# A change to a kernel

A Trainium2 kernel in raw Bass. Each change is traced through the code before it is run; then its result is given, and at the end why.

## The inputs

From the reference program:

~~~python
D_MODEL = 1024
BATCH = 1
SEQ = 256
DEPTH = 1
A_HEADS = 8
A_HEAD_DIM = 64
A_WIDTH = A_HEADS * A_HEAD_DIM
MOBA_BLOCK = 256
MOBA_TOPK = 3
MOBA_QCHUNK = 128
M_HEADS = 4
M_HEAD_DIM = 128
M_WIDTH = M_HEADS * M_HEAD_DIM
M_CONV = 4
M_CHUNK = 64
N_EXPERTS = 32
TOP_K = 4
D_FF = 1024
SWIGLU_LIMIT = 7.0
SWIGLU_ALPHA = 1.702
MOE_BLOCK = 256
ROPE_THETA = 10000.0
EPS = 1e-6
NEG = -1e30
IN_SIZES = (A_WIDTH, A_WIDTH, A_WIDTH, M_WIDTH, M_WIDTH, M_WIDTH, M_WIDTH, M_HEADS, M_HEADS, D_MODEL, D_MODEL)
IN_SPLITS = tuple(sum(IN_SIZES[:i + 1]) for i in range(len(IN_SIZES) - 1))
IN_COLS = sum(IN_SIZES)
kernel_name = 'hybrid_moba_mlstm_moe_block'
_drawn_inputs = setup_inputs
def setup_inputs(seed: int = 0) -> dict:
    key = jax.random.key(seed)
    ks = jax.random.split(key, 18)
    f32 = jnp.float32
    L = DEPTH
    def nrm(k, shape, scale):
        return jax.random.normal(k, shape, f32) * scale
    return {
        'x': nrm(ks[0], (BATCH, SEQ, D_MODEL), 1.0),
        'norm_mix_w': 1.0 + nrm(ks[1], (L, D_MODEL), 0.02),
        'w_in': nrm(ks[2], (L, D_MODEL, IN_COLS), D_MODEL ** -0.5),
        'm_conv_w': nrm(ks[3], (L, M_CONV, 2 * M_WIDTH), M_CONV ** -0.5),
        'm_conv_b': nrm(ks[4], (L, 2 * M_WIDTH), 0.01),
        'm_gate_bias': jnp.concatenate([nrm(ks[5], (L, M_HEADS), 0.1),
                                        3.0 + 3.0 * jax.random.uniform(ks[6], (L, M_HEADS), f32)], axis=-1),
        'm_head_norm_w': 1.0 + nrm(ks[7], (L, M_WIDTH), 0.02),
        'w_branch': nrm(ks[8], (L, A_WIDTH + M_WIDTH, D_MODEL), A_WIDTH ** -0.5),
        'w_out': nrm(ks[9], (L, D_MODEL, D_MODEL), D_MODEL ** -0.5),
        'norm_ffn_w': 1.0 + nrm(ks[10], (L, D_MODEL), 0.02),
        'w_router': nrm(ks[11], (L, D_MODEL, N_EXPERTS), D_MODEL ** -0.5),
        'b_router': nrm(ks[12], (L, N_EXPERTS), 0.01),
        'w_mlp1': nrm(ks[13], (L, N_EXPERTS, D_MODEL, 2 * D_FF), D_MODEL ** -0.5),
        'b_mlp1': nrm(ks[14], (L, N_EXPERTS, 2 * D_FF), 0.01),
        'w_mlp2': nrm(ks[15], (L, N_EXPERTS, D_FF, D_MODEL), D_FF ** -0.5),
        'b_mlp2': nrm(ks[16], (L, N_EXPERTS, D_MODEL), 0.01),
        'norm_final_w': 1.0 + nrm(ks[17], (D_MODEL,), 0.02),
    }
def setup_inputs(seed=0):
    import zlib
    import numpy as np
    out = dict(_drawn_inputs(seed))
    spreads = {}
    factors = {'m_conv_b': 3.531,
     'm_head_norm_w': 2.82,
     'b_mlp1': 8.0,
     'b_mlp2': 8.0,
     'norm_final_w': 2.869}
    for name, (base, spread) in spreads.items():
        noise = np.random.default_rng([zlib.crc32(name.encode()), seed]).standard_normal(out[name].shape)
        drawn = base * np.exp(spread * noise) if base else spread * noise
        out[name] = __import__('jax').numpy.asarray(drawn.astype(out[name].dtype))
    for name, factor in factors.items():
        out[name] = (out[name] * factor).astype(out[name].dtype)
    return out
~~~

## The kernel

This version passes the check below. Parts that the changes do not touch are left out, as marked.

~~~python
from contextlib import ExitStack
import numpy as np
import concourse.bass as bass
from concourse import mybir
F32 = mybir.dt.float32
F32R = mybir.dt.float32r
BF16 = mybir.dt.bfloat16
I32 = mybir.dt.int32
ALU = mybir.AluOpType
ACT = mybir.ActivationFunctionType
AX = mybir.AxisListType.X
P = 128
S = 256
TT = S // P
D = 1024
KB = D // P
AH, ADH = 8, 64
# ... lines 18 to 21 left out
E = 32
TOPK = 4
FF = 1024
C = 64
NR = S // C
# ... lines 27 to 29 left out
PIECES = 3
EPS = 1e-6
NEG = -1e30
N = 512
# ... lines 34 to 38 left out
SLOT = 2 * FF
EARLY = 1
RING = 12
HALF = SLOT // N
# ... lines 43 to 54 left out
ROWS = 4
# ... lines 56 to 60 left out
K_ID, K_LOWER, K_ONES, K_IOTA, K_ROW, K_FOLD = 0, 128, 256, 384, 640, 674
K_COS, K_SIN, K_MASK, K_MASKT, K_SEL, K_END = 706, 834, 898, 1026, 1154, 1666
# ... lines 63 to 103 left out
def build(nc, x, norm_mix_w, w_in, m_conv_w, m_conv_b, m_gate_bias, m_head_norm_w, w_branch, w_out,
          norm_ffn_w, w_router, b_router, w_mlp1, b_mlp1, w_mlp2, b_mlp2, norm_final_w, table, out):
    with ExitStack() as ctx:
# ... lines 107 to 113 left out
        cst = sb("cst", [P, K_END])
# ... lines 115 to 191 left out
        lg = sb("lg", [P, TT, 5, E])
        wfc = sb("wfc", [P, 2, ROWS])
        gate3 = nc.alloc_sbuf_tensor_at("gate_pieces", [P, TT, E + 1, PIECES], BF16, offset=lg_at)
        gate_rest = nc.alloc_sbuf_tensor_at("gate_rest", [P, TT, E + 1], F32, offset=lg_at + 512)
        mx8 = sb("mx8", [P, TT, 16])
        pos = sb("pos", [P, TT, E + 1])
        gate = sb("gate", [P, TT, E + 1])
        cnt = sb("cnt", [1, 5, E])
        first_item = sb("first_item", [1, E + 1], I32)
        item_expert = sb("item_expert", [1, ITEMS + 1], I32)
        item_sum = sb("item_sum", [1, ITEMS + 1])
        b1p = sb("b1p", [PIECES * E, 2 * FF], BF16)
        row_of = sb("row_of", [PIECES * E, C], BF16)
# ... lines 205 to 220 left out
        xgT = moe[:, 0:N].rearrange("p (j g s) -> p j g s", j=4, g=2)
        xg = moe[:, N:2 * N]
# ... lines 223 to 229 left out
        B = [ctx.enter_context(nc.psum_tensor(f"bank{i}", [P, N], F32)) for i in range(8)]
# ... lines 231 to 265 left out
        logits_done, router = sem("logits_done"), sem("router")
        rexp = sem("router_exp")
# ... lines 268 to 272 left out
        row_ready, biased = sem("bias_row_ready"), sem("biased")
        onehot, gath, xg_out, xg_turned, xg_ready = (sem("onehot"), sem("gathered"), sem("xg_out"), sem("xg_turned"),
                                                      sem("xg_ready"))
# ... lines 276 to 281 left out
        rope_step, router_step = sem("rope_step"), sem("router_step")
        count_step = sem("count_step")
# ... lines 284 to 286 left out
        ident = cst[:, K_ID:K_ID + P]
# ... lines 288 to 306 left out
        def _(sp):
            for t in range(TT):
                sp.dma_start(xs[:, t, :], x[0, t * P:(t + 1) * P, :]).then_inc(s_x, 16)
            sp.dma_start(cst[:, K_ID:K_ID + P], table[:, K_ID:K_ID + P]).then_inc(s_ident, 16)
            for u in range(Q_BRANCH):
                if u == 3:
                    sp.dma_start(cst[:, K_ID + P:K_END], table[:, K_ID + P:K_END]).then_inc(s_cst, 16)
                if u == 5:
                    sp.dma_start(wr[:, :, :], w_router[0].rearrange("(k p) n -> p k n", p=P)).then_inc(s_wr, 16)
                    sp.dma_start(brt[:, :], b_router[0:1, :].broadcast_to([P, E])).then_inc(s_wr, 16)
                if u == MIX_RING:
                    sp.dma_start(wfc[:, :, :], norm_ffn_w[0].rearrange("(g q j) -> q g j", g=2, j=ROWS)).then_inc(s_wfc, 16)
# ... lines 319 to 321 left out
                src = w_in2[k0:k0 + HALF * P, c:c + N].rearrange("(k p) n -> p k n", p=P)
                sp.dma_start(raw(u), src).then_inc(landed[slot_of(u)], 16)
# ... lines 324 to 326 left out
            for j in range(4):
                n, br = j // 2, 1 - j % 2
                sp.wait_ge(slots_used, Q_BRANCH + j - MIX_RING + 1)
                src = w_branch2[br * 4 * P:(br + 1) * 4 * P, n * N:(n + 1) * N].rearrange("(k p) n -> p k n", p=P)
                sp.dma_start(raw(Q_BRANCH + j), src).then_inc(landed[slot_of(Q_BRANCH + j)], 16)
            for j in range(4):
                n, half = j // 2, j % 2
# ... lines 334 to 337 left out
                src = w_out2[half * 4 * P:(half + 1) * 4 * P, n * N:(n + 1) * N].rearrange("(k p) n -> p k n", p=P)
                sp.dma_start(raw(Q_OUT + j), src).then_inc(landed[slot_of(Q_OUT + j)], 16)
            def load(e, i, place, pieces=1):
                if i < 4:
                    g, half = i // 2, i % 2
                    src = w_mlp1[0, e, g * N:(g + 1) * N, :].rearrange("(p s) n -> p (s n)", s=ROWS)
                    src = src[:, half * 2 * SLOT:(half + 1) * 2 * SLOT]
                else:
                    src = w_mlp2[0, e].rearrange("(p s) n -> p (s n)", s=2 * ROWS)[:, (i - 4) * 2 * SLOT:(i - 3) * 2 * SLOT]
# ... lines 347 to 352 left out
                elif pieces == 2:
                    at = [0, SLOT, SLOT + FF, 2 * SLOT] if i in half_landed else [0, SLOT, 2 * SLOT]
                    for a, b, done in zip(at, at[1:], (place_landed[place], piece_landed[i], half_landed.get(i))):
                        sp.dma_start(places[place].rearrange("p a n -> p (a n)")[:, a:b], src[:, a:b]).then_inc(done, 16)
                elif place is None:
                    sp.dma_start(once[:, :, :].rearrange("p a n -> p (a n)"), src).then_inc(once_landed, 16)
                else:
                    sp.dma_start(places[place].rearrange("p a n -> p (a n)"), src).then_inc(place_landed[place], 16)
            def wait_freed(after, i):
                sp.wait_ge(slots_used, after * PER_EXPERT + (Q_MOE - PER_EXPERT + 2 * i + 2))
            def load_quad(e, g, place):
                if g < 2:
                    src = w_mlp1[0, e, g * N:(g + 1) * N, :].rearrange("(p s) n -> p (s n)", s=ROWS)
                else:
                    src = w_mlp2[0, e].rearrange("(p s) n -> p (s n)", s=2 * ROWS)
                sp.dma_start(quads[place].rearrange("p a n -> p (a n)"), src).then_inc(place_landed[place], 16)
            sp.wait_ge(p_turned, AH)
            load(0, 0, 0)
            def load_half(e, i, place, k):
                if i < 4:
                    src = w_mlp1[0, e, i // 2 * N:(i // 2 + 1) * N, :].rearrange("(p s) n -> p (s n)", s=ROWS)
                    at = (i % 2 * 2 + k) * SLOT
                else:
                    src, at = w_mlp2[0, e].rearrange("(p s) n -> p (s n)", s=2 * ROWS), ((i - 4) * 2 + k) * SLOT
                sp.dma_start(places[place][:, k, :], src[:, at:at + SLOT]).then_inc(place_landed[place], 16)
# ... lines 378 to 463 left out
        def _(act):
# ... lines 465 to 477 left out
            def take(name, outs, func=ACT.Copy):
                n = SLICES.index(name)
                act.wait_ge(slots_used, 2 * n + 2)
                for j in range(2):
                    src = B[2 * (n % 2) + j][:, :]
                    dst = outs(j)
                    if len(dst.shape) == 3:
                        src = src.rearrange("p (a b) -> p a b", a=dst.shape[1])
                    nc.scalar.activation(dst, src, func).then_inc(taken[name], 1)
            def split(*units):
                for u in units:
# ... lines 489 to 492 left out
                    nc.scalar.activation(hi_flat(u), ring[:, slot_of(u), :], ACT.Copy).then_inc(hi_ready, 1)
# ... lines 494 to 499 left out
            nc.scalar.activation(xn[:, 1, :], xs[:, 1, :], ACT.Copy, scale=st[:, 7:8]).then_inc(xn_ready, 1)
# ... lines 501 to 509 left out
            nc.scalar.activation(wgh, wgate[:, :, :].rearrange("p k (g m) -> p k g m", g=2), ACT.Copy).then_inc(gate_hi, 1)
            split(2, 3)
            act.wait_ge(s_cst, 16)
            nc.scalar.activation(sel2[:, :], cst[0:64, K_SEL:K_SEL + MH * P], ACT.Copy).then_inc(sel_ready, 1)
            split(4)
            act.wait_ge(grow, 4)
            nc.scalar.activation(gr[:, 3, :], gr[:, 2, :], ACT.Exp, scale=-1.0).then_inc(gexp, 1)
# ... lines 517 to 539 left out
            for g in range(2):
                act.dma_start(b2t[g * C:g * C + E, :], b_mlp2[0, :, g * N:(g + 1) * N]).then_inc(b2_in, 16)
# ... lines 542 to 546 left out
            for h in range(MH):
                off = B[4 + h // 2][:, (h % 2) * S + P:(h % 2) * S + 2 * P]
                for b, (src, s0) in enumerate(((dg[:, 2 * h, :], 0), (off, 0), (dg[:, 2 * h + 1, :], 1))):
                    nc.scalar.activation(wm[:, h, b, :], src, ACT.Exp, bias=gcol[:, 0, s0, h:h + 1]).then_inc(wexp, 1)
# ... lines 551 to 562 left out
            def softmax(h):
# ... lines 564 to 566 left out
                for t in range(TT):
                    lo, hi = (0, P) if t == 0 else (P, 3 * P)
                    nc.scalar.activation(ps[:, h % 4, lo:hi], B[4 + h % 4][:, lo:hi], ACT.Exp,
                                         bias=am[:, h, 1, t:t + 1], scale=ADH ** -0.5,
                                         accum_out=am[:, h, 2, t:t + 1]).then_inc(probs, 1)
            def take_pT(h):
# ... lines 573 to 575 left out
                nc.scalar.activation(pt[:, h % 4, :], B[4 + h % 4][:, 0:3 * P], ACT.Copy).then_inc(pT_ready, 1)
# ... lines 577 to 588 left out
            for part in range(PIECES):
                act.dma_start(b1raw[part * E:(part + 1) * E, :], b_mlp1[0]).then_inc(b1_in, 16)
            act.dma_start(wfin[:, :], norm_final_w.rearrange("(a d) -> a d", a=1).broadcast_to([P, D])).then_inc(s_small2, 16)
# ... lines 592 to 601 left out
            def b1_piece(part, ready):
                act.wait_ge(b1_step, ready)
                rows_of = slice(0, (PIECES, 2, 1)[part] * E)
                nc.scalar.activation(b1p[rows_of, :], b1raw[rows_of, :], ACT.Copy).then_inc(b1_ready, 1)
            def merged_hi(t, n):
                act.wait_ge(mg_turned, 2 * n + t + 1)
                nc.scalar.activation(mhi[t][n][:, :, :], B[4 + 2 * t + n][:, :].rearrange("p (k s) -> p k s", k=4),
                                     ACT.Copy).then_inc(mgT_ready, 1)
# ... lines 610 to 613 left out
            def take_xT(t, n):
                act.wait_ge(xT_turned, 4 + 2 * n + t + 1)
                nc.scalar.activation(xnT[:, 4 * n:4 * n + 4, t * P:(t + 1) * P],
                                     B[4 + 2 * t + n][:, :].rearrange("p (k s) -> p k s", k=4), ACT.Copy).then_inc(xT_odd, 1)
            def ffn_root(t):
                act.wait_ge(sumsq, TT + TT + t + 1)
                act.wait_ge(meansq, TT + t + 1)
                nc.scalar.activation(st[:, 4 + t:5 + t], st[:, 9 + 2 * t:10 + 2 * t], ACT.Sqrt, scale=1.0 / D,
                                     bias=st[:, 2 + t:3 + t]).then_inc(root, 1)
# ... lines 623 to 634 left out
            act.wait_ge(b1_ready, PIECES)
            take_xT(0, 0)
            take_xT(1, 0)
            act.wait_ge(sumsq, TT + 2)
            square(0, 1)
            ffn_root(0)
            take_xT(0, 1)
# ... lines 642 to 660 stand in the diff
                nc.scalar.activation(sig, B[4][:, :], ACT.Sigmoid, scale=ALPHA).then_inc(sig_ready, 1)
                take_xg(i + 2)
                act.wait_ge(turned_b, i + 1)
                nc.scalar.activation(actT[:, 2:4, :], B[4][:, 0:2 * P].rearrange("p (j c) -> p j c", j=2), ACT.Copy)\
                  .then_inc(actT_b, 1)
                act.wait_ge(gate_summed, i + 1)
                act.wait_ge(slots_used, i * PER_EXPERT + (Q_MOE + PER_EXPERT))
                nc.scalar.activation(y_hi[:, :], B[7][:, :], ACT.Copy, scale=slot_gate[:, 0:1]).then_inc(yh_ready, 1)
# ... lines 669 to 673 left out
            def final_root(t):
                act.wait_ge(meansq, 2 * TT + t + 1)
                nc.scalar.activation(st[:, 4 + t:5 + t], st[:, 9 + 2 * t:10 + 2 * t], ACT.Sqrt, scale=1.0 / D,
                                     bias=st[:, 2 + t:3 + t]).then_inc(root, 1)
# ... lines 678 to 685 left out
        def _(pe):
            mm = nc.tensor.matmul
            tables = cst[:, K_LOWER:K_LOWER + S]
            def keep_warm(n, table, idle=B[7][:, 0:S]):
                for _ in range(n):
                    mm(idle, table[:, 0:P], table[:, 0:S], start=True, stop=True)
            def turn():
                pe.wait_ge(xn_ready, TT)
                for k in range(KB):
                    for t in range(TT):
                        last = nc.tensor.transpose(B[4 + k // 2][:, (k % 2) * S + t * P:(k % 2) * S + (t + 1) * P],
                                                   xn[:, t, k * P:(k + 1) * P], ident)
                    if k % 2:
                        last.then_inc(xT_turned, 1)
            def turn_x(t, n):
                pe.wait_ge(resid, 2 * n + t + 1)
                for k in range(4 * n, 4 * n + 4):
                    last = nc.tensor.transpose(B[4 + 2 * t + n][:, (k % 4) * P:(k % 4 + 1) * P],
                                               xs[:, t, k * P:(k + 1) * P], ident)
                last.then_inc(xT_turned, 1)
            def project(n, between=None):
                if n >= 2:
                    pe.wait_ge(taken[SLICES[n - 2]], 2)
                for u in (2 * n, 2 * n + 1):
                    w_hi, w_lo = by_k(hi_flat(u)), by_k(lo_flat(u))
                    for part, (w, x) in enumerate(((w_hi, xhi), (w_hi, xlo), (w_lo, xhi))):
# ... lines 712 to 720 left out
                        for j in range(2):
                            bank = B[2 * (n % 2) + j]
                            first, end = part == 0 and u % 2 == 0, part == 2 and u % 2 == 1
                            if n < 2:
                                for f in range(2):
                                    for k in range(HALF):
                                        last = mm(bank[:, f * S:(f + 1) * S],
                                                  w[:, k, (2 * j + f) * P:(2 * j + f + 1) * P],
                                                  x[:, (u % 2) * HALF + k, :], start=(first and f == 0 and k == 0),
                                                  stop=(end and k == HALF - 1), skip_group_check=True)
# ... lines 731 to 744 left out
            nc.tensor.transpose(B[0][:, 0:60], rows[:, :], ident[0:60, 0:60]).then_inc(rows_turned, 1)
# ... lines 746 to 778 left out
            for h in range(MH):
# ... lines 780 to 783 left out
                mm(o[:, S:S + MDH + 1], wm[:, h, 2, :], vaug[:, 1, h, :], start=False, stop=True).then_inc(mpv, 1)
# ... lines 785 to 895 left out
            for c in range(2 * TT):
# ... lines 897 to 900 left out
                halves = (range(0, 4), range(4, KB))
                steps = [(part, half) for half in halves for part in range(3)] if t else [(part, range(KB)) for part in range(3)]
                for part, ks in steps:
# ... lines 904 to 909 left out
                    for k in ks:
# ... lines 911 to 923 left out
                        last = mm(B[(c + 2) % 4][:, :], y[:, k % 4, :], w[:, k % 4, :],
                                  start=(part == 0 and k == 0), stop=(part == 2 and k == KB - 1))
# ... lines 926 to 941 left out
            sel = [lg[:, t, 1, :] for t in range(TT)]
            lower = cst[:, K_LOWER:K_LOWER + P]
            pe.wait_ge(chosen, 1)
            mm(B[6][:, 0:E], lower, sel[0], start=True, stop=True).then_inc(ranked, 1)
            mm(B[7][:, 0:E], ones, sel[0], start=True, stop=False)
            pe.wait_ge(chosen, 2)
            mm(B[7][:, 0:E], lower, sel[1], start=False, stop=True).then_inc(ranked, 1)
            mm(B[4][0:1, 0:E], ones[:, 0:1], sel[0], start=True, stop=False)
            mm(B[4][0:1, 0:E], ones[:, 0:1], sel[1], start=False, stop=True).then_inc(ranked, 1)
            def gather(ready):
                for t in range(TT):
                    pe.wait_ge(onehot, ready - 1 + t)
                    for g in range(2):
                        last = mm(B[6][g * C:(g + 1) * C, :], oneh[:, t, :], xs[:, t, g * N:(g + 1) * N],
                                  start=(t == 0), stop=(t == TT - 1), skip_group_check=True)
                last.then_inc(gath, 1)
            def turn_router_gates(ready):
                pe.wait_ge(gated_ready, ready)
                for t in range(TT):
                    last = nc.tensor.transpose(B[7][:, t * P:(t + 1) * P], gated[:, t, :], ident)
                last.then_inc(gt_turned, 1)
            def turn_gates(ready):
                pe.wait_ge(gated_ready, ready)
                wide = P + TT * PIECES
                for t in range(TT):
# ... lines 967 to 973 stand in the diff
            def scatter_b2():
                for t in range(TT):
                    for g in range(2):
                        for c in range(2):
                            o = c * C
                            mm(B[2 * t + g][o:o + C, :], gatedT[g * C:(g + 1) * C, t * P + o:t * P + o + C],
                               b2t[g * C:(g + 1) * C, :], start=False, stop=False, skip_group_check=True)
            def scatter(y, done=None):
                for t in range(TT):
                    for g in range(2):
                        last = mm(B[2 * t + g][:, :], ohT[g * C:(g + 1) * C, t, :], y[g * C:(g + 1) * C, :],
                                  start=False, stop=False, skip_group_check=True)
                    if done:
                        last.then_inc(done, 1)
# ... lines 988 to 994 stand in the diff
            pe.sem_inc(yh_ready, 1)
            pe.sem_inc(yl_ready, 1)
            pe.wait_ge(b1_ready, PIECES)
            pe.wait_ge(gated_zero, 3)
            landing = landings()
            def chunks(e):
# ... lines 1001 to 1016 left out
                        else:
                            past = [n for p, n in filter(None, landing[:CHUNKS * ((q + 1) * ROUND + c)]) if p == place]
                            assert 0 < need <= past[-1]
                    held.append((places[place_of(CHUNKS * (ROUND + c) + i)], place_landed[place],
                                 r * (16 * step) + 16 * (last - step * len(at))))
                return held
# ... lines 1023 to 1044 stand in the diff
                        pe.wait_ge(opened, 2 * TT)
                        scatter(y_hi)
                        scatter(y_lo)
                    if c == 2:
# ... lines 1049 to 1054 stand in the diff
                    mlp1(2 * c + 1, 0)
                    mlp1(2 * c + 1, 1).then_inc(slots_used, 1)
                pe.wait_ge(held[3][1], held[3][2])
                mlp1(KB - 2, 0)
                mlp1(KB - 1, 0).then_inc(glu_done, 1)
                if 3 in in_pieces:
                    pe.wait_ge(*in_pieces[3])
                mlp1(KB - 2, 1)
                if 3 in in_halves:
                    pe.wait_ge(*in_halves[3])
                mlp1(KB - 1, 1).then_inc(slots_used, 2)
                gather(2 * i + 4)
                pe.wait_ge(gT_ready, i + 2)
                for j in range(4):
                    if j % 2 == 0:
                        pe.wait_ge(act_ready, 2 * i + j // 2 + 1)
                    last = nc.tensor.transpose(B[7 if j < 2 else 4][:, (j % 2) * P:(j % 2 + 1) * P],
                                               actv[:, j * P:(j + 1) * P], ident)
# ... lines 1073 to 1075 left out
                turn_rows(i + 2)
                pe.wait_ge(actT_a, i + 1)
                for h in range(2):
                    pe.wait_ge(held[4 + h][1], held[4 + h][2])
                    for j in range(4):
# ... lines 1081 to 1086 left out
                        for g in range(2):
                            last = mm(B[7][g * C:(g + 1) * C, :], actT[:, j, h * C:(h + 1) * C],
                                      held[4 + h][0][:, j // 2, (j % 2) * D + g * N:(j % 2) * D + (g + 1) * N],
                                      start=(j == 0 and h == 0), stop=(j == 3 and h == 1), skip_group_check=True)
# ... lines 1091 to 1093 left out
            last_first = pe.value_load(first_item[0:1, E - 1:E], min_val=1, max_val=ITEMS - 1)
            items = pe.value_load(first_item[0:1, E:E + 1], min_val=1, max_val=ITEMS - 1)
            def experts(r, held):
                after = pe.value_load(first_item[0:1, bass.ds(r * ROUND + 1, 1)], min_val=1, max_val=ITEMS - 1)
                for c in range(1, ROUND + 1):
                    first = after
                    after = pe.value_load(first_item[0:1, bass.ds(r * ROUND + (c + 1), 1)], min_val=1, max_val=ITEMS - 1)
# ... lines 1101 to 1120 left out
        def _(dve):
# ... lines 1122 to 1124 left out
            v.tensor_tensor_reduce(xn[:, 0, :], xs[:, 0, :], xs[:, 0, :], 1.0, 0.0, ALU.mult, ALU.add,
                                   st[:, 0:1]).then_inc(sumsq, 1)
            dve.wait_ge(sumsq, TT)
            v.tensor_scalar(st[:, 2:2 + TT], st[:, 0:TT], 1.0 / D, EPS, ALU.mult, ALU.add).then_inc(meansq, TT)
            dve.wait_ge(root, TT)
            v.reciprocal(st[:, 6:6 + TT], st[:, 4:4 + TT]).then_inc(rstd, TT)
# ... lines 1131 to 1140 left out
            for k in range(4):
                dve.wait_ge(xT_turned, k // 2 + 1)
                src = B[4 + k // 2][:, (k % 2) * S:(k % 2 + 1) * S]
                v.tensor_scalar(xhi[:, k, :], src, wcol(NORM_MIX + k), None, ALU.mult).then_inc(xh_even, 1)
            for half in range(2):
                for k in range(4 * half, 4 * half + 4):
# ... lines 1147 to 1150 left out
                    src = B[4 + k // 2][:, (k % 2) * S:(k % 2 + 1) * S]
                    v.scalar_tensor_tensor(out=xlo[:, k, :], in0=src, scalar=wcol(NORM_MIX + k),
                                           in1=xhi[:, k, :].bitcast(F32), op0=ALU.mult, op1=ALU.subtract).then_inc(xlow, 1)
# ... lines 1154 to 1164 left out
            v.scalar_tensor_tensor(out=gr[:, 0, :], in0=B[4][0:MH, 0:S], scalar=gbias[:, 0:1], in1=gr[:, 3, :],
                                   op0=ALU.add, op1=ALU.add).then_inc(grow, 1)
            v.scalar_tensor_tensor(out=gr[:, 1, :], in0=gr[:, 1, :], scalar=gbias[:, 1:2], in1=gr[:, 2, :],
                                   op0=ALU.add, op1=ALU.add).then_inc(grow, 1)
# ... lines 1169 to 1174 left out
            v.tensor_scalar(gr[:, 3, :], gr[:, 3, :], 1.0, None, ALU.add).then_inc(grow, 1)
            dve.wait_ge(gexp, 2)
            v.scalar_tensor_tensor(out=gr[:, 4, :], in0=gr[:, 1, :], scalar=0.0, in1=gr[:, 3, :],
                                   op0=ALU.min, op1=ALU.subtract).then_inc(grow, 1)
            dve.wait_ge(grow, 6)
            v.tensor_tensor_scan(gr[:, 2, :], gr[:, 4, :], gr[:, 4, :], 0.0, ALU.add, ALU.bypass).then_inc(grow, 1)
            dve.wait_ge(grow, 7)
            v.tensor_tensor(gr[:, 5, :], gr[:, 0, :], gr[:, 2, :], ALU.subtract).then_inc(grow, 1)
            dve.wait_ge(grow, 8)
            v.tensor_tensor_scan(gr[:, 4, :], gr[:, 5, :], gr[:, 5, :], 0.0, ALU.max, ALU.bypass).then_inc(grow, 1)
            dve.wait_ge(grow, 9)
            v.tensor_scalar(m2[0:MH, :], gr[:, 4, :], -1.0, None, ALU.mult).then_inc(grow, 1)
            v.scalar_tensor_tensor(out=gr[:, 7, :], in0=gr[:, 2, :], scalar=-1.0, in1=gr[:, 4, :],
                                   op0=ALU.mult, op1=ALU.subtract).then_inc(grow, 1)
            dve.wait_ge(grow, 10)
            v.scalar_tensor_tensor(out=m2[32:32 + MH, :], in0=gr[:, 4, :], scalar=-1.0, in1=m2[0:MH, :].bitcast(F32),
                                   op0=ALU.mult, op1=ALU.subtract).then_inc(grow, 1)
            lows(4)
            def convolve(g):
                dve.wait_ge(tap, MH * (g + 1))
                for j in range(CONV - 2, -1, -1):
                    for b in range(MH * g, MH * (g + 1)):
# ... lines 1197 to 1199 left out
                        v.scalar_tensor_tensor(out=mqk[:, b, :], in0=pre[:, b, j:j + S], scalar=w,
                                               in1=mqk[:, b, :], op0=ALU.mult, op1=ALU.add).then_inc(conv, 1)
# ... lines 1202 to 1206 left out
            def rotate(g):
# ... lines 1208 to 1210 left out
                for t in range(TT):
                    src = B[2 * (n % 2) + t][:, :].rearrange("p (h d) -> p h d", h=AH)
# ... lines 1213 to 1217 left out
                    v.tensor_tensor(a, src, cos, ALU.mult).then_inc(rope_step, 1)
                    v.tensor_tensor(b[:, :, 32:64], src[:, :, 0:32], sin, ALU.mult).then_inc(rope_step, 1)
                    v.tensor_tensor(b[:, :, 0:32], src[:, :, 32:64], sin, ALU.mult).then_inc(taken[name], 1)
                    dve.wait_ge(rope_step, 4 * (TT * g + t) + 2)
                    dve.wait_ge(taken[name], t + 1)
                    v.tensor_tensor(o[:, :, 0:32], a[:, :, 0:32], b[:, :, 0:32], ALU.subtract).then_inc(rope_step, 1)
                    v.tensor_tensor(o[:, :, 32:64], a[:, :, 32:64], b[:, :, 32:64], ALU.add).then_inc(rope_step, 1)
# ... lines 1225 to 1238 left out
            for b in range(2):
                dst = dg[:, 4 * b:4 * b + 4, :]
                src = B[4 + b][:, :].rearrange("p (a s) -> p a s", a=4)
# ... lines 1242 to 1256 left out
            for h in range(MH):
# ... lines 1258 to 1266 left out
                v.reciprocal(dn[:, h, 1, :], dn[:, h, 0, :]).then_inc(mden, 1)
# ... lines 1268 to 1277 left out
            v.tensor_reduce(hs[:, 0, :, :].rearrange("p t h -> p (t h)"), hsq.rearrange("p (a d) -> p a d", a=8),
                            AX, ALU.add).then_inc(hnorm, 1)
            dve.wait_ge(hnorm, 2)
            v.tensor_scalar(hs[:, 1, :, :], hs[:, 0, :, :], 1.0 / MDH, EPS, ALU.mult, ALU.add).then_inc(hnorm, 1)
            lows(13, 14)
            dve.wait_ge(hroot, 1)
            v.reciprocal(hs[:, 3, :, :], hs[:, 2, :, :]).then_inc(ym, 1)
# ... lines 1285 to 1292 left out
            def head_max(h):
                dve.wait_ge(scored, h + 1)
                o = B[4 + h % 4]
                for t in range(TT):
                    d = o[:, 2 * P * t:2 * P * t + P]
                    v.tensor_tensor(d, d, mask, ALU.add).then_inc(masked, 1)
                dve.wait_ge(masked, 2 * h + 2)
                for t in range(TT):
                    lo, hi = (0, P) if t == 0 else (P, 3 * P)
                    v.tensor_reduce(am[:, h, 0, t:t + 1], o[:, lo:hi], AX, ALU.max).then_inc(smax, 1)
                dve.wait_ge(smax, 2 * h + 2)
                v.tensor_scalar(am[:, h, 1, :], am[:, h, 0, :], -ADH ** -0.5, None, ALU.mult).then_inc(nsmax, 1)
            def head_norm(h):
                dve.wait_ge(probs, 2 * h + 2)
                v.reciprocal(am[:, h, 3, :], am[:, h, 2, :]).then_inc(psum_r, 1)
# ... lines 1308 to 1312 left out
            def take_yaT(j):
                dve.wait_ge(apv, j + 1)
                src = B[4 + 2 * (j % 2)][:, 0:S]
                v.tensor_copy(yhi[:, j, :], src).then_inc(yhi_ready, 1)
                dve.wait_ge(yhi_ready, (0, 0, MH, MH)[j] + j + 1)
                v.tensor_tensor(yalo[:, j, :], src, yhi[:, j, :].bitcast(F32), ALU.subtract).then_inc(yaT_ready, 1)
# ... lines 1319 to 1326 left out
            for b in range(MH):
                dve.wait_ge(ym_turned, MH // 2)
                src = B[4 + b // 2 * 2 + 1][:, (b % 2) * S:(b % 2 + 1) * S]
                v.tensor_scalar(yhi[:, MH + b, :], src, wcol(HEAD_W + b), None, ALU.mult).then_inc(yhi_ready, 1)
                dve.wait_ge(yhi_ready, 2 + b + 1)
                v.scalar_tensor_tensor(out=ylo[1][:, b, :], in0=src, scalar=wcol(HEAD_W + b),
                                       in1=yhi[:, MH + b, :].bitcast(F32), op0=ALU.mult, op1=ALU.subtract)\
# ... lines 1334 to 1339 left out
            v.tensor_tensor(wr[:, :, :], wr[:, :, :], cols[:, NORM_FFN:NORM_FFN + KB].unsqueeze(2).broadcast_to([P, KB, E]),
# ... lines 1341 to 1347 left out
            def take_merged_lo(t, n):
                dve.wait_ge(mgT_ready, 2 * n + t + 1)
                v.tensor_tensor(mlo[t][n][:, :, :], B[4 + 2 * t + n][:, :].rearrange("p (k s) -> p k s", k=4),
                                mhi[t][n][:, :, :].bitcast(F32), ALU.subtract).then_inc(mlo_ready, 1)
            dve.wait_ge(taken["gm1"], 2)
            for c in range(2 * TT):
# ... lines 1354 to 1362 left out
                v.tensor_tensor(mg[:, t, cut], sga[:, t, cut], sgm[:, t, cut], ALU.add).then_inc(merged, 1)
                if c == 0:
                    lows(26, 27)
                if c == 1:
                    dve.wait_ge(b1_in, 16 * PIECES)
                    v.tensor_scalar(b1raw[:, FF:2 * FF], b1raw[:, FF:2 * FF], 1.0, None, ALU.add).then_inc(b1_step, 1)
# ... lines 1369 to 1371 left out
                    take_merged_lo(1, 0)
                    take_merged_lo(0, 1)
            def b1_rest(part):
                dve.wait_ge(b1_ready, part + 1)
                rows_of = slice(0, (2 - part) * E)
                v.tensor_tensor(b1raw[rows_of, :], b1raw[rows_of, :], b1p[rows_of, :], ALU.subtract).then_inc(b1_step, 1)
# ... lines 1378 to 1383 stand in the diff
                v.reciprocal(st[:, 6 + t:7 + t], st[:, 4 + t:5 + t]).then_inc(rstd, 1)
            def take_logits(t):
                dve.wait_ge(logits_done, (1, 3)[t])
                v.tensor_copy(lgT[:, t * P:(t + 1) * P], B[4 + 2 * t][:, 0:P]).then_inc(lgT_ready, 1)
            def scale_logits(t):
                dve.wait_ge(s_wr, 16 * 2)
                dve.wait_ge(rstd, TT + t + 1)
                dve.wait_ge(logits_done, 2 * t + 2)
# ... lines 1392 to 1405 stand in the diff
                cut = slice(n * N, (n + 1) * N)
                if t == 0:
                    dve.wait_ge(mixed, n + 1)
                else:
                    dve.wait_ge(slots_used, Q_OUT + 2 * (n + 1))
                v.tensor_tensor(xs[:, t, cut], B[(c + 2) % 4][:, :], xs[:, t, cut], ALU.add).then_inc(resid, 1)
# ... lines 1412 to 1414 left out
                if c == 1:
                    v.memset(gated, 0.0).then_inc(gated_zero, 1)
                    v.memset(ohT[:, :, :].bitcast(F32), 0.0).then_inc(gated_zero, 1)
                    v.tensor_copy(turner[:, 0:P], ident).then_inc(gated_zero, 1)
                if n == 0:
                    dve.wait_ge(sumsq, TT + c + 1)
                    v.tensor_scalar(st[:, 2 + t:3 + t], st[:, 8 + 2 * t:9 + 2 * t], 1.0 / D, EPS, ALU.mult, ALU.add)\
# ... lines 1422 to 1431 left out
            choose(1)
            def place(e, i):
                first = dve.value_load(first_item[0:1, bass.ds(e, 1)], min_val=0, max_val=ITEMS)
                r = nc.s_assert_within(i - first, 0, NR - 1, skip_runtime_bounds_check_because=
                                       "an expert has 1 to NR tiles, by the sum that made the table")
                return cst[:, bass.ds(r * C + K_IOTA, C)], [pos[:, t, bass.ds(e, 1)] for t in range(TT)]
# ... lines 1438 to 1448 stand in the diff
                v.scalar_tensor_tensor(out=pos[:, t, 0:E], in0=B[6 + t][:, 0:E], scalar=1.0,
                                       in1=lg[:, t, 1, :], op0=ALU.add, op1=ALU.mult).then_inc(pos_ready, 1)
                dve.wait_ge(pos_ready, 2 + t + 1)
# ... lines 1452 to 1479 stand in the diff
            for g in range(2):
                v.tensor_copy(gated[:, :, g * C:g * C + E], gate[:, :, 0:E]).then_inc(gated_ready, 1)
# ... lines 1482 to 1505 stand in the diff
                                    places.unsqueeze(1).broadcast_to([P, 2, C]), at[t], None, ALU.is_equal)\
                     .then_inc(gated_ready, 1)
                v.tensor_copy(turner[:, P:P + TT * PIECES].rearrange("p (t c) -> p t c", c=PIECES),
                              gate3[:, :, e, :].rearrange("p t a c -> p t (a c)")).then_inc(gated_ready, 1)
            own_of(cst[:, K_IOTA:K_IOTA + C], [pos[:, t, 0:1] for t in range(TT)], slice(0, 1))
# ... lines 1511 to 1521 stand in the diff
                after_this = dve.value_load(item_expert[0:1, bass.ds(i + 1, 1)], min_val=0, max_val=E)
                places, at = place(after_this, i + 1)
                one_hots(places, at)
                dve.wait_ge(biased, i + 1)
                bias_row(after_this)
                dve.wait_ge(gt_turned, i + 2)
                wide = P + TT * PIECES
                v.tensor_reduce(slot_gate[:, :], B[7][:, P:P + TT * (wide + PIECES)].rearrange("p (t s) -> p t s", t=TT)[:, :, 0:PIECES],
                                mybir.AxisListType.XY, ALU.add).then_inc(gate_summed, 1)
# ... lines 1531 to 1537 left out
                 .then_inc(act_step, 1)
                dve.wait_ge(slots_used, i * PER_EXPERT + (Q_MOE + KB))
                v.tensor_scalar(B[5][:, :], B[5][:, :], LIMIT + 1.0, 1.0 - LIMIT, ALU.min, ALU.max).then_inc(act_step, 1)
                dve.wait_ge(act_step, 3 * i + 3)
                for j in (0, 2):
                    v.tensor_tensor(actv.rearrange("p (s q) -> p q s", s=ROWS)[:, :, j:j + 2],
                                    B[5][:, :].rearrange("p (q s) -> p q s", s=ROWS)[:, :, j:j + 2],
# ... lines 1545 to 1551 stand in the diff
                                       in1=y_hi[:, :].bitcast(F32), op0=ALU.mult, op1=ALU.subtract).then_inc(yl_ready, 1)
            def final_mean(t):
                dve.wait_ge(sumsq, 3 * TT + 2 * t + 1)
                v.tensor_scalar(st[:, 2 + t:3 + t], st[:, 8 + 2 * t:9 + 2 * t], 1.0 / D, EPS, ALU.mult, ALU.add)\
                 .then_inc(meansq, 1)
            def final_rstd(t):
                dve.wait_ge(root, 2 * TT + t + 1)
                v.reciprocal(st[:, 6 + t:7 + t], st[:, 4 + t:5 + t]).then_inc(rstd, 1)
# ... lines 1560 to 1569 left out
            v.tensor_tensor_reduce(xn[:, 1, N:D], xs[:, 1, N:D], xs[:, 1, N:D], 1.0, 0.0, ALU.mult, ALU.add,
# ... lines 1571 to 1596 left out
~~~

## The check

Each version is built for the chip and then run in the instruction-level simulator with its race detector on. The run must end, and the outputs must be finite and agree with the reference within bounds. A version can fail by a data race, a semaphore race, a deadlock, NaN or inf, wrong values, a read of memory that it has not written, or a refusal by the build. The simulator fills memory that was never written with NaN and refuses most reads of bytes that still belong to an earlier tile.

## Change 1, to the kernel above

~~~diff
--- before.py
+++ after.py
@@ -642,19 +642,23 @@
             square(1, 1)
             ffn_root(1)
             preload(ACT.Exp)
-            act.wait_ge(router_step, 4 * TT + 1)
+            act.wait_ge(router_step, 3 * TT + 2)
             for t in range(TT):
-                nc.scalar.activation(lg[:, t, 2, :], lg[:, t, 0, :], ACT.Exp, bias=mx8[:, t, 8:9]).then_inc(rexp, 1)
+                nc.scalar.activation(lg[:, t, 2, :], lg[:, t, 0, :], ACT.Exp, bias=mx8[:, t, 12:13]).then_inc(rexp, 1)
             def take_xg(ready):
                 act.wait_ge(gath, ready)
                 nc.scalar.activation(xg.rearrange("p (s q) -> p s q", s=ROWS),
                                      B[6][:, :].rearrange("p (q s) -> p s q", s=ROWS), ACT.Copy).then_inc(xg_out, 1)
-            take_xg(1)
+            act.wait_ge(gath, 1)
+            for half in range(2):
+                nc.scalar.activation(xg.rearrange("p (s q) -> p s q", s=ROWS)[:, 2 * half:2 * half + 2],
+                                     B[6][:, :].rearrange("p (q s) -> p s q", s=ROWS)[:, 2 * half:2 * half + 2], ACT.Copy)\
+                  .then_inc(xg_out, 1)
             for t in range(TT):
                 for g in range(2):
                     nc.scalar.activation(B[2 * t + g][:, :], xs[:, t, g * N:(g + 1) * N], ACT.Copy).then_inc(opened, 1)
             act.wait_ge(firsts, 1)
-            act.wait_ge(count_step, 14)
+            act.wait_ge(count_step, 11)
             items = act.value_load(first_item[0:1, E:E + 1], min_val=1, max_val=ITEMS - 1)
             with act.Fori(0, items) as i:
                 act.wait_ge(glu_done, i + 1)
@@ -967,7 +971,7 @@
                     last = mm(B[7][:, t * wide:(t + 1) * wide], own[:, t, :], turner[:, :], start=True, stop=True)
                 last.then_inc(gt_turned, 1)
             def turn_rows(ready):
-                pe.wait_ge(xg_out, ready)
+                pe.wait_ge(xg_out, ready + 1)
                 for j in range(4):
                     last = nc.tensor.transpose(B[6][:, j * P:(j + 1) * P], xg[:, j * P:(j + 1) * P], ident)
                 last.then_inc(xg_turned, 1)
@@ -988,7 +992,11 @@
             gather(2)
             pe.wait_ge(firsts, 1)
             after_first = pe.value_load(first_item[0:1, 1:2], min_val=1, max_val=ITEMS - 1)
-            turn_rows(1)
+            for half in range(2):
+                pe.wait_ge(xg_out, half + 1)
+                for j in range(2):
+                    last = nc.tensor.transpose(B[6 - half][:, j * P:(j + 1) * P], xg[:, (2 * half + j) * P:(2 * half + j + 1) * P], ident)
+                last.then_inc(xg_turned, 1)
             turn_router_gates(2)
             pe.wait_ge(b2_in, 32)
             pe.wait_ge(yw_zero, 3)
@@ -1023,22 +1031,24 @@
             def by_group(columns, g):
                 return columns.rearrange("p (q g s) -> p g q s", g=2, s=ROWS)[:, g]
             def item(i, held, in_pieces={}, in_halves={}):
-                pe.wait_ge(row_ready, i + 1)
-                for u in range(2):
-                    for g in range(2):
-                        last = mm(B[4 + u][g * C:(g + 1) * C, :], row_of[:, :],
-                                  by_group(b1p[:, u * FF:(u + 1) * FF], g), start=True, stop=False,
-                                  skip_group_check=True)
-                last.then_inc(biased, 1)
-                pe.wait_ge(xg_ready, i + 1)
+                def add_bias():
+                    pe.wait_ge(row_ready, i + 1)
+                    for u in range(2):
+                        for g in range(2):
+                            last = mm(B[4 + u][g * C:(g + 1) * C, :], row_of[:, :],
+                                      by_group(b1p[:, u * FF:(u + 1) * FF], g), start=False, stop=False,
+                                      skip_group_check=True)
+                    last.then_inc(biased, 1)
+                pe.wait_ge(xg_ready, 2 * i + 1)
                 def mlp1(k, u):
                     for g in range(2):
                         last = mm(B[4 + u][g * C:(g + 1) * C, :], xgT[:, k % 4, k // 4, :],
                                   by_group(held[k // 2][0][:, k % 2, u * FF:(u + 1) * FF], g),
-                                  start=False, stop=(k == KB - 1), skip_group_check=True)
+                                  start=(k == 0), stop=(k == KB - 1), skip_group_check=True)
                     return last
                 for c in range(3):
                     if c == 1:
+                        add_bias()
                         pe.wait_ge(gT_ready, i + 1)
                         pe.wait_ge(yh_ready, i + 1)
                         pe.wait_ge(yl_ready, i + 1)
@@ -1049,6 +1059,8 @@
                         turn_gates(3 * i + 5)
                     pe.wait_ge(held[c][1], held[c][2])
                     mlp1(2 * c, 0)
+                    if c == 0:
+                        pe.wait_ge(xg_ready, 2 * i + 2)
                     mlp1(2 * c, 1).then_inc(slots_used, 1)
                     if c in in_pieces:
                         pe.wait_ge(*in_pieces[c])
@@ -1378,6 +1390,9 @@
             b1_rest(0)
             take_merged_lo(1, 1)
             v.memset(pos[:, :, E:E + 1], 0.0).then_inc(pos_ready, 1)
+            v.memset(mx8[:, :, 8:8 + TOPK], 3.0e38).then_inc(router_step, 1)
+            v.memset(first_item[:, 0:1], 0).then_inc(count_step, 1)
+            v.tensor_copy(row_of[:, :], cst[0:PIECES * E, K_ROW:K_ROW + 1].broadcast_to([PIECES * E, C])).then_inc(row_ready, 1)
             v.memset(gate[:, :, E:E + 1], 0.0).then_inc(pos_ready, 1)
             def ffn_norm(t):
                 dve.wait_ge(root, TT + t + 1)
@@ -1392,14 +1407,13 @@
                 v.scalar_tensor_tensor(out=lg[:, t, 0, :], in0=B[5][:, t * E:(t + 1) * E], scalar=st[:, 6 + t:7 + t],
                                        in1=brt[:, :], op0=ALU.mult, op1=ALU.add).then_inc(router_step, 1)
             def choose(t):
-                dve.wait_ge(router_step, 4 * t + 1)
+                dve.wait_ge(router_step, 3 * t + 2)
                 v.max(out=mx8[:, t, 0:8], in_=lg[:, t, 0, :]).then_inc(router_step, 1)
-                dve.wait_ge(router_step, 4 * t + 2)
-                v.memset(mx8[:, t, TOPK:8], 3.0e38).then_inc(router_step, 1)
-                dve.wait_ge(router_step, 4 * t + 3)
-                v.match_replace(out=lg[:, t, 3, :], in_to_replace=mx8[:, t, 0:8], in_values=lg[:, t, 0, :],
+                dve.wait_ge(router_step, 3 * t + 3)
+                v.match_replace(out=lg[:, t, 3, :], in_to_replace=mx8[:, t, :].rearrange("p (a b) -> p a b", a=2)[:, :, 0:TOPK],
+                                in_values=lg[:, t, 0, :],
                                 imm_value=-3.0e38).then_inc(router_step, 1)
-                dve.wait_ge(router_step, 4 * t + 4)
+                dve.wait_ge(router_step, 3 * t + 4)
                 v.tensor_tensor(lg[:, t, 1, :], lg[:, t, 0, :], lg[:, t, 3, :], ALU.not_equal).then_inc(chosen, 1)
             for c in range(2 * TT):
                 t, n = c % 2, c // 2
@@ -1438,11 +1452,10 @@
             def one_hots(places, at):
                 for t in range(TT):
                     v.tensor_scalar(oneh[:, t, :], places, at[t], st[:, 6 + t:7 + t], ALU.is_equal, ALU.mult).then_inc(onehot, 1)
-            def take_xgT(ready):
-                dve.wait_ge(xg_turned, ready)
-                v.tensor_tensor(xgT, B[6][:, :].rearrange("p (j g s) -> p j g s", j=4, g=2),
-                                wfc[:, :, :].rearrange("p g j -> p j g").unsqueeze(3).broadcast_to([P, ROWS, 2, C]), ALU.mult)\
-                 .then_inc(xg_ready, 1)
+            def take_xgT(half, src):
+                v.tensor_tensor(xgT[:, 2 * half:2 * half + 2], src.rearrange("p (j g s) -> p j g s", j=2, g=2),
+                                wfc[:, :, 2 * half:2 * half + 2].rearrange("p g j -> p j g").unsqueeze(3)
+                                .broadcast_to([P, 2, 2, C]), ALU.mult).then_inc(xg_ready, 1)
             for t in range(TT):
                 dve.wait_ge(chosen, t + 1)
                 dve.wait_ge(ranked, t + 1)
@@ -1452,28 +1465,26 @@
                 v.tensor_scalar(oneh[:, t, :], cst[:, K_IOTA:K_IOTA + C], pos[:, t, 0:1], st[:, 6 + t:7 + t],
                                 ALU.is_equal, ALU.mult).then_inc(onehot, 1)
             dve.sem_inc(gT_ready, 1)
-            v.tensor_scalar(mx8[:, :, 8:9], mx8[:, :, 0:1], -1.0, None, ALU.mult).then_inc(router_step, 1)
+            v.tensor_scalar(mx8[:, :, 12:13], mx8[:, :, 0:1], -1.0, None, ALU.mult).then_inc(router_step, 1)
             dve.wait_ge(ranked, TT + 1)
-            v.tensor_scalar(cnt[:, 0, :], B[4][0:1, 0:E], C + 0.5, 1.0, ALU.is_gt, ALU.add).then_inc(count_step, 1)
-            v.tensor_scalar(cnt[:, 1, :], B[4][0:1, 0:E], 2 * C + 0.5, None, ALU.is_gt).then_inc(count_step, 1)
-            v.tensor_scalar(cnt[:, 2, :], B[4][0:1, 0:E], 3 * C + 0.5, None, ALU.is_gt).then_inc(count_step, 1)
-            v.memset(first_item[:, 0:1], 0).then_inc(count_step, 1)
+            v.tensor_tensor(cnt[:, 0:NR - 1, :], B[4][0:1, 0:E].unsqueeze(1).broadcast_to([1, NR - 1, E]),
+                            cst[0:1, K_IOTA + C - 1:K_IOTA + (NR - 1) * C:C].unsqueeze(2).broadcast_to([1, NR - 1, E]),
+                            ALU.is_gt).then_inc(count_step, 1)
+            dve.wait_ge(count_step, 2)
+            v.tensor_reduce(cnt[:, 4, :], cnt[:, 0:NR - 1, :].rearrange("p j e -> p e j"), AX, ALU.add).then_inc(count_step, 1)
+            dve.wait_ge(count_step, 3)
+            v.tensor_tensor_scan(cnt[:, 3, :], cnt[:, 4, :], cst[0:1, K_ONES:K_ONES + E], 0.0, ALU.add, ALU.add)\
+             .then_inc(count_step, 1)
             dve.wait_ge(count_step, 4)
-            v.tensor_tensor(cnt[:, 0, :], cnt[:, 0, :], cnt[:, 1, :], ALU.add).then_inc(count_step, 1)
-            dve.wait_ge(count_step, 5)
-            v.tensor_tensor(cnt[:, 0, :], cnt[:, 0, :], cnt[:, 2, :], ALU.add).then_inc(count_step, 1)
-            dve.wait_ge(count_step, 6)
-            v.tensor_tensor_scan(cnt[:, 3, :], cnt[:, 0, :], cnt[:, 0, :], 0.0, ALU.add, ALU.bypass).then_inc(count_step, 1)
-            dve.wait_ge(count_step, 7)
             v.tensor_copy(first_item[:, 1:E + 1], cnt[:, 3, :]).then_inc(firsts, 1)
             dve.wait_ge(rexp, 2)
             v.tensor_tensor(lg[:, :, 4, :], lg[:, :, 2, :], lg[:, :, 1, :], ALU.mult).then_inc(router, 1)
             dve.wait_ge(router, 1)
-            v.tensor_reduce(mx8[:, :, 9:10].rearrange("p t a -> p (t a)"), lg[:, :, 4, :], AX, ALU.add).then_inc(router, 1)
+            v.tensor_reduce(mx8[:, :, 13:14].rearrange("p t a -> p (t a)"), lg[:, :, 4, :], AX, ALU.add).then_inc(router, 1)
             dve.wait_ge(router, 2)
-            v.reciprocal(mx8[:, :, 10:11], mx8[:, :, 9:10]).then_inc(router, 1)
+            v.reciprocal(mx8[:, :, 14:15], mx8[:, :, 13:14]).then_inc(router, 1)
             dve.wait_ge(router, 3)
-            v.tensor_tensor(gate[:, :, 0:E], lg[:, :, 4, :], mx8[:, :, 10:11].broadcast_to([P, TT, E]), ALU.mult)\
+            v.tensor_tensor(gate[:, :, 0:E], lg[:, :, 4, :], mx8[:, :, 14:15].broadcast_to([P, TT, E]), ALU.mult)\
              .then_inc(router, 1)
             dve.wait_ge(router, 4)
             dve.wait_ge(gated_zero, 2)
@@ -1482,24 +1493,25 @@
             def bias_row(e):
                 v.tensor_copy(row_of[:, :], cst[0:PIECES * E, bass.ds(e + K_ROW, 1)].broadcast_to([PIECES * E, C]))\
                  .then_inc(row_ready, 1)
-            v.tensor_copy(row_of[:, :], cst[0:PIECES * E, K_ROW:K_ROW + 1].broadcast_to([PIECES * E, C])).then_inc(row_ready, 1)
             spread = moe[0:1, N:N + ITEMS * E].rearrange("p (i e) -> p i e", e=E)
             dve.wait_ge(s_wfc, 16)
-            take_xgT(1)
+            for half in range(2):
+                dve.wait_ge(xg_turned, half + 1)
+                take_xgT(half, B[6 - half][:, 0:2 * P])
             dve.wait_ge(gt_turned, 1)
             v.tensor_copy(gatedT, B[7][:, 0:S]).then_inc(lgT_ready, 1)
             dve.wait_ge(mg_turned, 2 * TT)
             dve.wait_ge(firsts, 1)
             v.tensor_copy(gate3[:, :, :, 0], gate[:, :, :]).then_inc(count_step, 1)
+            dve.wait_ge(count_step, 5)
+            v.tensor_tensor(gate_rest[:, :, :], gate[:, :, :], gate3[:, :, :, 0], ALU.subtract).then_inc(count_step, 1)
+            dve.wait_ge(count_step, 6)
+            v.tensor_copy(gate3[:, :, :, 1], gate_rest[:, :, :]).then_inc(count_step, 1)
+            dve.wait_ge(count_step, 7)
+            v.tensor_tensor(gate_rest[:, :, :], gate_rest[:, :, :], gate3[:, :, :, 1], ALU.subtract).then_inc(count_step, 1)
             dve.wait_ge(count_step, 8)
-            v.tensor_tensor(gate_rest[:, :, :], gate[:, :, :], gate3[:, :, :, 0], ALU.subtract).then_inc(count_step, 1)
+            v.tensor_copy(gate3[:, :, :, 2], gate_rest[:, :, :]).then_inc(count_step, 1)
             dve.wait_ge(count_step, 9)
-            v.tensor_copy(gate3[:, :, :, 1], gate_rest[:, :, :]).then_inc(count_step, 1)
-            dve.wait_ge(count_step, 10)
-            v.tensor_tensor(gate_rest[:, :, :], gate_rest[:, :, :], gate3[:, :, :, 1], ALU.subtract).then_inc(count_step, 1)
-            dve.wait_ge(count_step, 11)
-            v.tensor_copy(gate3[:, :, :, 2], gate_rest[:, :, :]).then_inc(count_step, 1)
-            dve.wait_ge(count_step, 12)
             def own_of(places, at, e):
                 for t in range(TT):
                     v.tensor_scalar(own[:, t, :].rearrange("p (g s) -> p g s", g=2),
@@ -1511,11 +1523,11 @@
             v.tensor_tensor(spread, cnt[:, 3, :].unsqueeze(1).broadcast_to([1, ITEMS, E]),
                             cst[0:1, K_IOTA:K_IOTA + ITEMS].unsqueeze(2).broadcast_to([1, ITEMS, E]), ALU.is_lt)\
              .then_inc(count_step, 1)
-            dve.wait_ge(count_step, 13)
+            dve.wait_ge(count_step, 10)
             v.tensor_reduce(item_sum[:, 0:ITEMS], spread, AX, ALU.add).then_inc(count_step, 1)
-            dve.wait_ge(count_step, 14)
+            dve.wait_ge(count_step, 11)
             v.tensor_copy(item_expert[:, 0:ITEMS], item_sum[:, 0:ITEMS]).then_inc(count_step, 1)
-            dve.wait_ge(count_step, 15)
+            dve.wait_ge(count_step, 12)
             items = dve.value_load(first_item[0:1, E:E + 1], min_val=1, max_val=ITEMS - 1)
             with dve.Fori(0, items) as i:
                 dve.wait_ge(gath, i + 1)
@@ -1545,7 +1557,9 @@
                                     lin.rearrange("p (q s) -> p q s", s=ROWS)[:, :, j:j + 2], ALU.mult).then_inc(act_ready, 1)
                 dve.wait_ge(turned_a, i + 1)
                 v.tensor_copy(actT[:, 0:2, :], B[7][:, 0:2 * P].rearrange("p (j c) -> p j c", j=2)).then_inc(actT_a, 1)
-                take_xgT(i + 2)
+                dve.wait_ge(xg_turned, i + 3)
+                for half in range(2):
+                    take_xgT(half, B[6][:, half * 2 * P:(half + 1) * 2 * P])
                 dve.wait_ge(gate_summed, i + 1)
                 dve.wait_ge(yh_ready, i + 2)
                 v.scalar_tensor_tensor(out=y_lo[:, :], in0=B[7][:, :], scalar=slot_gate[:, 0:1],
~~~

### Trace

1. Hunks in order.
 - ACT: the exp wait becomes `3 * TT + 2`, its bias column moves from 8 to 12, the first `take_xg(1)` becomes two copies each raising `xg_out`, and the `count_step` wait goes from 14 to 11.
 - PE `turn_rows`: `xg_out` wait is `ready + 1`.
 - PE before the loop: two pairs of transposes into `B[6 - half]`, each pair raising `xg_turned`.
 - PE `item`: the bias matmuls move to c == 1 with `start=False`; `start=(k == 0)` goes onto `mlp1`; `xg_ready` waits are `2 * i + 1` and `2 * i + 2`.
 - DVE: early memsets of `mx8[:, :, 8:12]` and `first_item[:, 0:1]`, and an early `row_of` copy.
 - `choose`: the memset goes; `in_to_replace` is a [P, 2, 4] view.
 - `take_xgT` works by halves; `cnt` is computed by compare, reduce, scan; `count_step` is renumbered; the loop waits `xg_turned` at i + 3.

2. `router_step` values. Early memset gives 1, `scale_logits(0)` gives 2, and `choose(0)` waits for 2. Max gives 3 (wait 3), match_replace gives 4 (wait 4). For t = 1: scale 5 (wait 5), max 6 (wait 6), match 7 (wait 7). The negation gives 8, and ACT waits for 3*2+2 = 8. The exact place of the `scale_logits` calls is left out, but the old numbering, 1, 4, 5, had the same sequence minus one step per t. The counts agree.

3. Does match_replace still see the same eight values? `mx8` is [P, TT, 16]. The view "p (a b) -> p a b" with a=2, cut to 0:4, picks columns 0..3 and 8..11: the four largest and four of 3.0e38. Columns 12, 13, 14 now hold the negated maximum, the sum and the reciprocal, so none overwrites 8..11. Eight elements per partition are supplied as before. Whether the builder takes the two-dimensional free shape is not stated by the Trainium skill; it is a 3-D access pattern within one tensor row, with a legal element step.

4. `count_step` values. Early memset 1; compare 2 (wait 2); reduce 3 (wait 3); scan 4 (wait 4); `gate3` first piece 5, then 6, 7, 8, 9 with waits 5 to 8 on the printed lines: copy →5, wait 5; subtract →6, wait 6; copy →7, wait 7; subtract →8, wait 8; copy →9, wait 9. `spread` gives 10, its reduce 11, `item_expert` 12. ACT's wait for 11 means that the reduce has read `spread`, which overlays `xg`. That is the same event as the old 14.

5. Do the thresholds match? The slice `K_IOTA + 63 : K_IOTA + 192 : 64` has elements 63, 127, 191, three of them, as NR - 1 = 3 asks. `pos` is rank + 1 and is compared with iota from its first column, and `spread` tests the end against iota[i], so iota[j] = j + 1. The thresholds are 64, 128, 192, equal to 64.5 and so on for integer counts. One input is PSUM, the other SBUF. The reduce writes `cnt[:, 4, :]`, inside [1, 5, E]. The scan adds state, extra tiles and 1, which reproduces the old "+1" in `cnt[:, 0, :]`. Values close.

6. `row_of` early: `row_ready` still gets its first increment once, the source `cst` was used by DVE long before through the rope tables, and no printed reader of `row_of` precedes the item loop. `first_item[:, 0:1]` is written before `firsts` with waits on `count_step` between.

7. The first turn of rows. ACT now runs, after `act.wait_ge(gath, 1)`:
 half 0: reads `B[6][:, :].rearrange("p (q s) -> p s q", s=ROWS)[:, 0:2]`, i.e. columns 4q and 4q+1 for q = 0..127, then `xg_out` = 1.
 half 1: reads columns 4q+2 and 4q+3, i.e. 2, 3, 6, 7, ..., 510, 511 of the same bank, then `xg_out` = 2.
 PE runs `pe.wait_ge(xg_out, half + 1)` and, for half 0, `nc.tensor.transpose(B[6 - half][:, j * P:(j + 1) * P], ...)` with j = 0, 1. That writes `B[6][:, 0:256]` as soon as `xg_out` is 1.

8. Is there another wait that holds PE until ACT's second read of `B[6]` is over? Ahead of the transposes PE has `gather(2)`, which waits on `onehot`, and `pe.wait_ge(firsts, 1)`. `firsts` comes from DVE's scan path, which waits on `ranked` and `count_step` and not on `xg_out`. The old code had `pe.wait_ge(xg_out, 1)` after one copy that read the whole bank, so that one wait covered every reader. Now value 1 covers only columns 4q, 4q+1. ACT's FIFO queue orders its second copy after its first, but not before a PE write.

9. Overlap: PE writes columns 0..255 of bank 6 on all 128 partitions; ACT's second copy reads columns 2, 3, 6, 7, ..., 254, 255 among them. The bytes are the same. The PSUM page of the Trainium skill also makes a TensorE write and a ScalarE read in one bank and quadrant at once a collision, even at disjoint columns. Half 1 goes to `B[5]` after `xg_out` 2, when bank 6 would already have been safe; the order of the banks leaves the early pair in the bank still being read. The wrong data would land in `xg` columns 256..511, though the race itself comes first.

10. Remaining places. `xg_turned`: 2 before the loop, then 1 per item, so i + 3 is right; `turn_rows(i + 2)` waits `xg_out` i + 3, and there are 2 + (i + 1). `xg_ready`: 2 per item, so 2i+1 and 2i+2 are right. `mlp1(0, 0)` and `mlp1(1, 0)` use xgT rows 0 and 1, half 0; k = 2 comes at c = 1, after 2i+2. `B[5]` is first written by `mlp1(0, 1)` behind `xg_ready` 2, after DVE has read `B[5][:, 0:256]`.

11. Bias order: `mlp1` with k = 0 starts each bank, the two g halves lie on partitions 0..63 and 64..127, thus different quadrants, and each covers 512 columns. The bias at c = 1 accumulates with `start=False`. DVE's `biased` wait at i + 1 is met before PE needs `gt_turned` or the next `row_ready`, so no cycle appears.

12. Weighing: counts, thresholds and loop waits close. The one open fault is step 9, present on the single pass before the loop: PE's write to bank 6 has no order against ACT's second read of it, and the copies stand back to back, so the windows should overlap. A data race on PSUM bank 6 is the forecast first failure; a builder refusal of the [P, 2, 4] match operand is a small remaining risk.

Verdict before the run: it fails with a data race (chance of passing: 3 in 100).

### Result

The version failed with a data race.

~~~text
PsumBankConflict: PSUM bank conflict (core 0): PE WRITE(bank6) and the earlier Activation READ(bank6) both use PSUM bank 6, partitions 0-31, and nothing orders them: the earlier instruction is Activation instruction #147 and engine PE is only synchronized with Activation instructions through #146.
Prior Instruction I-1053 : ACT Activation out=[dt.float32@xn_set+768:[[2048, 128], [1, 256]]] in=[dt.float32@bank6_set+2:[[512, 128], [1, 2], [4, 128]], 0, 1, 0] func=ActivationFunctionType.Copy  update:S[xg_out]++1
Current Instruction I-2314 :  PE Matmult wait:S[xg_out]>=1 out=[dt.float32@bank6_set:[[512, 128], [1, 128]]] in=[dt.float32@cst_set:[[1666, 128], [1, 128]], dt.float32@xn_set+512:[[2048, 128], [1, 128]]] start_tensor_calc=True stop_tensor_calc=True is_transpose=True tile_size=(128, 128) tile_position=(0, 0) 
~~~

## Trying a fix

Steps 7 to 9 found this fault. `I-1053`, Activation #147, is the second copy, reading `bank6` from element 2. `I-2314` is the first transpose of half 0; its `S[xg_out]>=1` orders PE only through #146. The early pair needs a bank that no copy still reads, so the two banks must be exchanged.

~~~diff
--- before.py
+++ after.py
@@ -996,5 +996,5 @@
                 pe.wait_ge(xg_out, half + 1)
                 for j in range(2):
-                    last = nc.tensor.transpose(B[6 - half][:, j * P:(j + 1) * P], xg[:, (2 * half + j) * P:(2 * half + j + 1) * P], ident)
+                    last = nc.tensor.transpose(B[5 + half][:, j * P:(j + 1) * P], xg[:, (2 * half + j) * P:(2 * half + j + 1) * P], ident)
                 last.then_inc(xg_turned, 1)
             turn_router_gates(2)
@@ -1498,5 +1498,5 @@
             for half in range(2):
                 dve.wait_ge(xg_turned, half + 1)
-                take_xgT(half, B[6 - half][:, 0:2 * P])
+                take_xgT(half, B[5 + half][:, 0:2 * P])
             dve.wait_ge(gt_turned, 1)
             v.tensor_copy(gatedT, B[7][:, 0:S]).then_inc(lgT_ready, 1)
~~~

Half 0 now writes bank 5, whose last DVE reads in `scale_logits` precede `onehot`; half 1 writes bank 6 only after `xg_out` 2, past both copies. DVE reads the matching banks. `mlp1(0, 1)` meets bank 5 after `xg_ready` 2, and the next `gather` meets bank 6 later still. No count changes. The remaining risk is a hidden fault in the item loop or in left-out lines, which seems small. Chance of passing: 88 in 100.

The patched version passed the check.

The run confirms the bank exchange, though not on a chip. It cures the fault: the early pair avoids bank 6, and the early start on `xg_out` 1 stays. The try says that the banks "must be exchanged", which is too strong: a wait for `xg_out` 2 ahead of the early pair would also order its write after both copies, but would give up the early start. That the last `scale_logits` read of bank 5 comes before `onehot` rests on calls in left-out lines. The `xg_ready` wait for `2 * i + 2` at c == 0 now orders more than bank 5 needs before the loop; it could stand at c == 1, ahead of k = 2.

## Why change 1 failed

The deciding rule comes from the message: two engines on one bank and partition group need an order. The PSUM page of the Trainium skill states the same hazard per bank and quadrant.

Before the change, one `take_xg(1)` read the whole bank and `turn_rows(1)` waited for it, so value 1 covered every read.

On a chip the result would be harmed if the accesses overlap in time: the PSUM page reports `PSUM_COLLISION` and wrong read data, and here the bytes overlap too. Not run on a chip.

The trace in hindsight. The forecast was right, and by the true cause. Steps 7 to 9 decided it.

Two side remarks are false. Step 2 says that the old `router_step` numbering had the same sequence "minus one step per t"; the old `choose` had one step more per t, its memset, with waits at `4 * t + 1` to `4 * t + 4`, and lacked the one early memset. The new counts of step 2 are right. Step 11 says "before PE needs `gt_turned`". On the printed lines PE raises `gt_turned`, and DVE waits for it with `dve.wait_ge(gt_turned, i + 2)`. PE's own wait in `turn_gates` is on `gated_ready`. The conclusion of no cycle still agrees with the patched version, which keeps that order.

Step 2 rests on left-out `scale_logits` calls, and step 5 infers the iota values. The patched version keeps both, and keeps the [P, 2, 4] match operand doubted in step 12, so the build accepts it.

To carry over. When one copy out of a PSUM bank is split into several with a semaphore count each, check that any write by another engine into the bank and partition group that the copies read is ordered after the last of those copies, by the last count or by another wait, even where the data it needs is ready at the first.
